# A change to a kernel

A Trainium2 kernel in raw Bass. Each change is traced through the code before it is run; then its result is given, and at the end why.

## The inputs

From the reference program:

~~~python
D_MODEL = 1024
BATCH = 1
SEQ = 256
DEPTH = 1
DEC_BATCH = 1
DEC_SEQ = 1024
PAST_LEN = 256
GRID_W = 64
N_DIR = 2
HG_WIDTH = 512
HG_HEADS = 4
HG_DK = 128
HG_DV = HG_WIDTH // HG_HEADS
HG_CHUNK = 16
LRU_WIDTH = 512
LRU_BLOCKS = 8
LRU_BLOCK = LRU_WIDTH // LRU_BLOCKS
LRU_C = 8.0
CONV_W = 4
CONV_LEFT = 2
D_FF = 4 * D_MODEL
EPS = 1e-6
POS_BASE = 10000.0
HG_QF = N_DIR * HG_HEADS * HG_DK
SPLITS = (HG_QF, 2 * HG_QF, 2 * HG_QF + HG_WIDTH, 2 * HG_QF + 2 * HG_WIDTH,
          2 * HG_QF + 2 * HG_WIDTH + LRU_WIDTH)
IN_COLS = 2 * HG_QF + 2 * HG_WIDTH + 2 * LRU_WIDTH
MIX_WIDTH = HG_WIDTH + LRU_WIDTH
kernel_name = "hybrid_hgrn2_rglru_diffusion_step"
_drawn_inputs = setup_inputs
def setup_inputs(seed: int = 0) -> dict:
    key = jax.random.key(seed)
    ks = jax.random.split(key, 26)
    def nrm(k, shape, s):
        return jax.random.normal(k, shape, jnp.float32) * s
    a8 = jax.random.uniform(ks[20], (DEPTH, N_DIR, LRU_WIDTH), jnp.float32, minval=0.9, maxval=0.999)
    a = a8 ** (1.0 / LRU_C)
    lam = jnp.log(a) - jnp.log1p(-a)
    return {
        'x_prompt': nrm(ks[0], (BATCH, SEQ, D_MODEL), 1.0),
        'x_sample': nrm(ks[1], (DEC_BATCH, DEC_SEQ, D_MODEL), 1.0),
        'c': nrm(ks[2], (DEC_BATCH, D_MODEL), 1.0),
        'state_hgrn': nrm(ks[3], (DEC_BATCH, DEPTH, N_DIR, HG_HEADS, HG_DK, HG_DV), 0.3),
        'state_rglru': nrm(ks[4], (DEC_BATCH, DEPTH, N_DIR, LRU_WIDTH), 0.5),
        'c_ctx': nrm(ks[5], (D_MODEL,), 1.0),
        'w_ada': nrm(ks[6], (DEPTH, D_MODEL, 6 * D_MODEL), 0.5 * D_MODEL ** -0.5),
        'b_ada': nrm(ks[7], (DEPTH, 6 * D_MODEL), 0.02),
        'norm1_gain': 1.0 + nrm(ks[8], (DEPTH, D_MODEL), 0.02),
        'norm2_gain': 1.0 + nrm(ks[9], (DEPTH, D_MODEL), 0.02),
        'w_in': nrm(ks[10], (DEPTH, D_MODEL, IN_COLS), D_MODEL ** -0.5),
        'hg_lb_logits': nrm(ks[11], (DEPTH + 1, N_DIR, HG_HEADS, HG_DK), 0.5),
        'hg_norm_gain': 1.0 + nrm(ks[12], (DEPTH, HG_HEADS, HG_DV), 0.02),
        'conv_w': nrm(ks[13], (DEPTH, CONV_W, LRU_WIDTH), CONV_W ** -0.5),
        'conv_b': nrm(ks[14], (DEPTH, LRU_WIDTH), 0.02),
        'lru_wa': nrm(ks[15], (DEPTH, N_DIR, LRU_BLOCKS, LRU_BLOCK, LRU_BLOCK), LRU_BLOCK ** -0.5),
        'lru_ba': nrm(ks[16], (DEPTH, N_DIR, LRU_WIDTH), 0.02),
        'lru_wx': nrm(ks[17], (DEPTH, N_DIR, LRU_BLOCKS, LRU_BLOCK, LRU_BLOCK), LRU_BLOCK ** -0.5),
        'lru_bx': nrm(ks[18], (DEPTH, N_DIR, LRU_WIDTH), 0.02),
        'lru_lambda': lam,
        'w_out': nrm(ks[21], (DEPTH, MIX_WIDTH, D_MODEL), MIX_WIDTH ** -0.5),
        'w_ff1': nrm(ks[22], (DEPTH, D_MODEL, D_FF), D_MODEL ** -0.5),
        'w_ff2': nrm(ks[23], (DEPTH, D_FF, D_MODEL), D_FF ** -0.5),
        'final_gain': 1.0 + nrm(ks[24], (D_MODEL,), 0.02),
    }
def setup_inputs(seed=0):
    import zlib
    import numpy as np
    out = dict(_drawn_inputs(seed))
    spreads = {}
    factors = {'state_hgrn': 64.0,
     'state_rglru': 3.594,
     'norm1_gain': 3.32,
     'norm2_gain': 18.345,
     'hg_norm_gain': 23.437,
     'lru_ba': 21.96,
     'lru_bx': 8.0,
     'final_gain': 24.529}
    for name, (base, spread) in spreads.items():
        noise = np.random.default_rng([zlib.crc32(name.encode()), seed]).standard_normal(out[name].shape)
        drawn = base * np.exp(spread * noise) if base else spread * noise
        out[name] = __import__('jax').numpy.asarray(drawn.astype(out[name].dtype))
    for name, factor in factors.items():
        out[name] = (out[name] * factor).astype(out[name].dtype)
    return out
~~~

## The kernel

This version passes the check below. Parts that the changes do not touch are left out, as marked.

~~~python
import concourse.bass as bass
from concourse import mybir
from contextlib import ExitStack
F32 = mybir.dt.float32
F32R = mybir.dt.float32r
I32 = mybir.dt.int32
ALU = mybir.AluOpType
ACT = mybir.ActivationFunctionType
P = 128
D_MODEL = 1024
CTX, LAT = 256, 1024
TOKENS = CTX + LAT
GRID_W = 64
KT = D_MODEL // P
IN_BLOCKS, FF_BLOCKS, ADA_BLOCKS = 32, 32, 48
HEADS, DIRS = 4, 2
# ... lines 17 to 21 left out
TOK_BLOCKS = ((0, 256), (256, 512), (768, 512))
# ... lines 23 to 49 left out
def first(i):
    return isinstance(i, int) and i == 0
def is_last(h):
    return isinstance(h, int) and h == HEADS - 1
# ... lines 54 to 56 left out
def exact_product(nc, out, w_hi, w_lo, x_hi, x_lo, start, stop):
    nc.tensor.matmul(out, w_lo, x_hi, start=start, stop=False)
    nc.tensor.matmul(out, w_hi, x_lo, start=False, stop=False)
    return nc.tensor.matmul(out, w_hi, x_hi, start=False, stop=stop)
# ... lines 61 to 68 left out
def modulation_add(nc, g, bank, at_col, first_block, blocks):
    n = 4 * blocks
    return nc.vector.tensor_tensor(
        g.mod[:, ds(first_block, n), :].rearrange("p (j b) c -> p j b c", b=blocks), turned_rows(bank, at_col, blocks),
        g.v("b_ada", first_block, n).rearrange("p (j b) -> p j b", b=blocks).unsqueeze(3).broadcast_to([P, 4, blocks, 2]),
        ALU.add)
def at(nc, name, shape, dtype, kb):
    return nc.alloc_sbuf_tensor_at(name, shape, dtype, offset=AREA + int(kb * KB))
def modulation_and_input(nc, g, a):
    ctx = ExitStack()
    with ctx:
        sem = lambda n: ctx.enter_context(nc.semaphore(n))
# ... lines 81 to 124 left out
        def _(act):
# ... lines 126 to 136 left out
            def spread_rows(b):
                t0, n = TOK_BLOCKS[b]
# ... lines 139 to 158 left out
            act.wait_ge(rstd_all_ready, len(TOK_BLOCKS))
# ... lines 160 to 217 left out
        def _(dve):
# ... lines 219 to 222 left out
            def move(c):
# ... lines 224 to 231 left out
                for r in range(2):
                    row = 2 * (c - CTX_CHUNKS) + r
                    nc.vector.tensor_tensor(
                        x[:, 0:4, c * P + r * GRID_W:c * P + (r + 1) * GRID_W],
                        low[:, :].rearrange("p (f t) -> p f t", f=4)[:, :, r * GRID_W:(r + 1) * GRID_W],
                        pos_r[:, :, row:row + 1].broadcast_to([P, 4, GRID_W]), ALU.add).then_inc(moved, 1)
                nc.vector.tensor_tensor(
                    x[:, 4:8, at_c].rearrange("p f (r c) -> p f r c", r=2),
                    high[:, :].rearrange("p (f r c) -> p f r c", f=4, r=2),
                    pos_c[:, :, :].unsqueeze(2).broadcast_to([P, 4, 2, GRID_W]), ALU.add).then_inc(moved, 1)
# ... lines 242 to 245 left out
            def add_up(c):
                s = c % 2
                dve.wait_ge(squared, c + 1)
                nc.vector.tensor_tensor(sq[:, s, 0:4, :], sq[:, s, 0:4, :], sq[:, s, 4:8, :], ALU.add
# ... lines 250 to 253 left out
                nc.vector.tensor_tensor(sq_sum[:, s, :, :], sq[:, s, 0:2, :], sq[:, s, 2:4, :], ALU.add
# ... lines 255 to 269 left out
            nc.vector.scalar_tensor_tensor(g.amp1[:, :, :], g.mod[:, 8:16, :], 1.0,
                                           g.v("norm1", 0, 8).unsqueeze(2).broadcast_to([P, 8, 2]), ALU.add, ALU.mult
# ... lines 272 to 275 left out
class FirstNorm:
# ... lines 277 to 338 left out
    def first_products(self, pe, banks, signal):
        nc, g, w = self.nc, self.g, self.weights
        def step(s, b, k):
            x_hi, x_lo = self.moving(g.h_hi, k, b), self.moving(g.h_lo, k, b)
            last = exact_product(nc, g.bank[banks[3 * s + b]][:, 0:(CTX + 2, 512, 512)[b]], w.hi[:, s, k * P:(k + 1) * P],
# ... lines 344 to 381 left out
    def __init__(self, nc, name, kb, sem=None, raw_slots=2):
# ... lines 383 to 396 left out
S_SMALL = 8
GATE_BLOCKS = ((0, 1), (2,))
S_TURN = S_LEVELS + 1
EARLY, LATE = (0, 1, 2, 4, 5, 6), (3, 7)
S_EARLY = LEAD
OUT_UNITS = 3 * KT
S_HEAD_SPLIT = S_GATES + 1
S_TILE_SPLIT = S_GATES + 7
# ... lines 405 to 411 stand in the diff
        uses = [("diag",)]
        for l in range(MASKED):
            if l + S_LEVELS == S_TURN:
                uses += [("vt", n) for n in range(3)]
            uses += [("level", l)]
        uses += [("half32",), ("half64", 0), ("half64", 1)]
        uses += [("kt", d, n) for d, n in STATE_ORDER] + [("ds", d, n) for d, n in STATE_ORDER]
        uses += [("out", n) for n in range(3)] + [("sum", n) for n in range(3)]
# ... lines 420 to 438 left out
    def filled(self, ins, name):
        ins.then_inc(self.full[self.bank(name)], 1)
    def read(self, ins, name):
        ins.then_inc(self.free[self.bank(name)], 1)
def state_steps(d, n):
    c0, k = GROUPS[n]
    steps = []
    for c in (range(c0, c0 + k) if d == 0 else reversed(range(c0, c0 + k))):
        if c == (1, 0)[d]:
            steps.append((c, None))
        elif c != (CHUNKS - 1, CTX_CHUNKS)[d]:
            steps.append((c, c + 1 - 2 * d))
    return steps
def unit_bank(h, u):
    return FIRST_BANKS[u] if first(h) and u < 6 else u % 2
# ... lines 454 to 459 stand in the diff
STATE_STEPS = sum(len(state_steps(d, n)) - 1 for d, n in STATE_ORDER)
CONV_N = 7
SERIES = 8
SMALL_STEPS = 4 + 2 + 5 + (SERIES - 1) + 4
class FeedForward:
    SHIFT = slice(CTX, CTX + 2)
    HALF = LAT // 2
    PAIRS = FF_BLOCKS // 2
# ... lines 468 to 560 left out
    def sync_first(self, sp, late_full, late_added):
# ... lines 562 to 564 left out
        sp.wait_ge(late_full, OUT_UNITS)
        for s in range(2):
            sp.dma_start(self.w[1][0][:, s, :], a["w_ff1"][2 + s, :, :]).then_inc(self.w_in[1], 16)
        sp.wait_ge(late_added, OUT_UNITS)
# ... lines 569 to 573 left out
        for t0, n, c in SEGS:
# ... lines 575 to 587 left out
        for i, (t0, n, c) in enumerate(SEGS):
# ... lines 589 to 612 left out
    def sums_of_weights(self, dve, p, q):
# ... lines 614 to 620 left out
        nc.vector.tensor_tensor(s(self.S1), a21, a22, ALU.add).then_inc(self.s_made, 1)
# ... lines 622 to 643 left out
    def context_step(self, q, s, k, bank):
        lo, hi = self.w[q][1], self.w[q][2]
        cols = slice(k * P, (k + 1) * P)
        return exact_product(self.nc, self.g.bank[bank][:, 0:CTX + 2], hi[:, s, cols], lo[:, s, cols],
                             self.h_hi[0][:, k, :], self.h_lo[0][:, k, :], k == 0, k == KT - 1)
    def product(self, i, q):
        (w_hi, w_lo), (x_hi, x_lo) = self.left(i, q), self.right(i)
        for j in range(KT // 2):
            cols = slice(j * P, (j + 1) * P)
            last = exact_product(self.nc, self.bank(i)[:, :], w_hi[:, cols], w_lo[:, cols], x_hi[:, j, :], x_lo[:, j, :],
                                 j == 0, j == KT // 2 - 1)
        return last
    def plain_pair(self, pe, late_added):
# ... lines 657 to 660 left out
        def latent(s, k):
            cols = slice(k * P, (k + 1) * P)
            for b in range(2):
                t = slice(b * self.HALF, (b + 1) * self.HALF)
                last = exact_product(nc, g.bank[self.PLAIN_BANKS[s][b]][:, :], hi[:, s, cols], lo[:, s, cols],
# ... lines 666 to 669 left out
        for k in range(KT):
            pe.wait_ge(self.lo_done, 2 * k + 2)
            if k < KT - 1:
                latent(0, k)
                if k == 0:
                    pe.wait_ge(late_added, OUT_UNITS)
# ... lines 676 to 748 left out
    def finish_block(self, dve, n, i, p, other):
        dve.wait_ge({2: self.full2, 3: self.full3, 4: self.full4, 5: self.full5}[i], p)
        self.nc.vector.tensor_tensor(self.c[n][:, :], self.bank(i)[:, :], other[:, :], ALU.add).then_inc(self.read[n], 1)
# ... lines 752 to 784 left out
        t0 = CTX + (n % 10 - 1) * self.HALF
        sp.dma_start(self.g.hidden[ds(p * 2 + n // 20), :, t0:t0 + self.HALF].rearrange("a p n -> p (a n)"), self.c[n][:, :]
                     ).then_inc(self.stored[n], 16)
    def vector_pair(self, dve, p, q, last=False):
# ... lines 789 to 799 left out
        nc.vector.tensor_tensor(self.u2[:, :], self.bank(6)[:, :], self.p1[:, :], ALU.add).then_inc(self.u2_made, 1)
# ... lines 801 to 805 left out
        nc.vector.tensor_tensor(self.c[12][:, :], self.bank(5)[:, :], self.u2[:, :], ALU.add).then_inc(self.u4_made, 1)
# ... lines 807 to 811 left out
        nc.vector.tensor_tensor(self.c[21][:, :], self.bank(7)[:, :], self.u2[:, :], ALU.add).then_inc(self.u3_made, 1)
# ... lines 813 to 949 left out
    def chunks_of(self, b):
        return range(TOK_BLOCKS[b][0] // P, sum(TOK_BLOCKS[b]) // P)
# ... lines 952 to 988 left out
        for t, t0 in ((self.t_raw[0], CTX), (self.t_raw[2], CTX + self.HALF)):
# ... lines 990 to 1050 left out
    def tensor(self, pe, late_added):
        nc, g = self.nc, self.g
        self.plain_pair(pe, late_added)
# ... lines 1054 to 1058 left out
        def group(n, tiles, following, last=False, between=lambda u: None):
            for u in range(self.UNITS):
                m, b = self.place(u, last)
                t0, tn = TOK_BLOCKS[b]
# ... lines 1063 to 1065 left out
                for i, (f, slot, turn) in enumerate(tiles):
# ... lines 1067 to 1069 left out
                    ins = exact_product(nc, self.unit_bank(u)[:, 0:tn], self.down[slot][2][:, cols], self.down[slot][1][:, cols],
                                        self.hid[slot][2][:, t0:t0 + tn], self.hid[slot][1][:, t0:t0 + tn],
                                        i == 0, i == len(tiles) - 1)
                ins.then_inc(self.unit_full[u % 4], 1)
# ... lines 1074 to 1093 left out
    def vector(self, dve):
# ... lines 1095 to 1142 left out
        def add(n, u, last=False):
            m, b = self.place(u, last)
            t0, tn = TOK_BLOCKS[b]
# ... lines 1146 to 1148 left out
            xs = self.x[:, m, t0:t0 + tn]
            nc.vector.scalar_tensor_tensor(xs, self.unit_bank(u)[:, 0:tn], g.m(40 + m, int(b > 0)), xs, ALU.mult, ALU.add
                                           ).then_inc(self.unit_added[u % 4], 1)
        def group(n, tiles, following):
            hidden_at, down_at = ((13, 15, 17, 19), (3, 6, 9, 21)) if first(n) else ((3, 8, 13, 18), (5, 10, 15, 20))
            for u in range(self.UNITS):
                add(n, u)
# ... lines 1156 to 1162 left out
        def add_sums(i):
            dve.wait_ge(self.y_squared, 2 * i + 2)
            nc.vector.tensor_tensor(self.total[:, i:i + 1], self.sums[:, i, 0:1], self.sums[:, i, 1:2], ALU.add
# ... lines 1166 to 1176 left out
        for u in range(self.UNITS):
            add(len(self.SIZES) - 1, u, True)
# ... lines 1179 to 1190 left out
def small_constants(nc, dve, g, small, done, from_act):
    count = [0]
    def link(ins):
        count[0] += 1
        ins.then_inc(done, 1)
# ... lines 1196 to 1205 left out
    link(vec.tensor_scalar(t(1), t(0), -1.0, 1.0, ALU.mult, ALU.add))
    link(vec.tensor_scalar(t(2), t(0), 1.0, -1.0, ALU.mult, ALU.add))
    dve.wait_ge(from_act, 2)
    link(vec.tensor_scalar(t(9), t(7), 2.0, None, ALU.add))
# ... lines 1210 to 1213 left out
    for n in range(SERIES - 1, 0, -1):
        link(vec.scalar_tensor_tensor(t(13), t(13), 1.0 / (2 * n + 1), t(12), ALU.add, ALU.mult))
    link(vec.scalar_tensor_tensor(t(13), t(13), 1.0, t(11), ALU.add, ALU.mult))
    link(vec.scalar_tensor_tensor(t(13), t(13), 2.0, t(8), ALU.mult, ALU.add))
# ... lines 1218 to 1220 left out
def projections_and_mixers(nc, g, a):
    ctx = ExitStack()
    with ctx:
        ctx.enter_context(nc.cleanup_on_exit())
        sem = lambda n: nc.alloc_semaphore("mx_" + n)
# ... lines 1226 to 1260 left out
        lru_w = buf("lru_w", [P, DIRS, 2, 64], 199.5)
        masks = buf("masks", [P, MASKS, 32], 201.5)
        small = buf("small", [P, 16, 8], 203)
        bias, bias_ready = buf("bias", [P, 2, 2], 203.5), sem("bias_ready")
        early_hi = buf("early_ctx_hi", [P, 6, CTX], 0, F32R), buf("early_lat_hi", [P, 6, LAT], 16, F32R)
        early_lo = buf("early_ctx_lo", [P, 6, CTX], 8, F32R), buf("early_lat_lo", [P, 6, LAT], 48, F32R)
        early_block = lambda t, b: t[1][:, :, 512 * (b - 1):512 * b] if b else t[0][:, :, :]
        out_at = ((104, 114), (72, 76), (40, 44))
# ... lines 1269 to 1275 stand in the diff
        late_lo = [buf("late_lo0", row, at_row(7), F32R), buf("late_lo1", row, at_row(14), F32R)]
        tile_hi = buf("tile_hi", row, at_row(8), F32R)
        lb, one_lb, neg_lb = (small[:, i, :] for i in range(3))
        ada_in, conditioned, rows_ready, rows_turned, mod_done = (
            two("ada_in"), sem("conditioned"), sem("rows_ready"), sem("rows_turned"), sem("mod_done"))
        amp_ready = sem("amp_ready")
        stored = two("stored")
        unit_full, staged = two("unit_full"), two("staged")
# ... lines 1284 to 1300 left out
        out_in = [sem(f"out_in{i}") for i in range(3)]
        out_hi_ready, out_lo_ready = sem("out_hi_ready"), sem("out_lo_ready")
        early_full, early_added, late_full, late_added = (
            sem("early_full"), sem("early_added"), sem("late_full"), sem("late_added"))
# ... lines 1305 to 1309 left out
        def wait_evicted(eng, h, t):
            eng.wait_ge(staged[t % 2], (h * (PER_HEAD // 2) + t // 2) * 3 + 3)
        def qk_count(level):
            return 2 + DIRS * level
        def turns(eng, project, mix, out):
# ... lines 1315 to 1317 left out
            def turn(h, last):
                for u in range(SLOTS):
                    if u >= SLOTS - LEAD:
                        with_step(h, u, last, h, u + LEAD - SLOTS)
                    elif first(h):
# ... lines 1323 to 1325 left out
            for h in range(HEADS):
                turn(h, is_last(h))
            for step in range(LEAD, SLOTS):
                out(step)
                mix(HEADS - 1, step)
        block = ctx.enter_context(nc.Block())
        @block.sync
        def _(sp):
# ... lines 1334 to 1343 left out
            def load_early(b):
                t0, n = TOK_BLOCKS[b]
# ... lines 1346 to 1350 left out
            def load_out(m):
                i = out_slot(m)
                sp.dma_start(out_raw[i][:, :], a["w_out"][m, :, :]).then_inc(out_in[i], 16)
# ... lines 1354 to 1372 left out
            def project(h, u, last):
                load_tiles(h, u)
                if last and u == 22:
# ... lines 1376 to 1379 left out
                    sp.dma_start(out_raw[0][:, :], a["w_out"][0, :, :]).then_inc(out_in[0], 16)
                    sp.wait_ge(head_stored, (HEADS - 1) * 32)
                    sp.wait_ge(tile_stored, (HEADS - 1) * 32)
# ... lines 1383 to 1386 left out
                if u % 3 == 0 and not (first(h) and j == 0):
                    if j + 1 < PER_HEAD:
                        load_modulation(h, j + 1)
                    elif not last:
                        load_modulation(h + 1, 0)
                if u % 3 == 1:
                    if first(h) and j == 0:
                        pass
                    elif j + 2 < PER_HEAD:
                        load_weights(h, j + 2)
                    elif not last:
                        load_weights(h + 1, j + 2 - PER_HEAD)
            def mix(h, step):
# ... lines 1400 to 1431 left out
                if step == SLOTS - 1 and not is_last(h):
                    sp.wait_ge(late_hi_ready, h * 2 + 2)
                    sp.dma_start(g.mix_hi[ds(h + HEADS - 1), :, :].rearrange("a p n -> p (a n)"), tile_hi[:, :].bitcast(F32)
                                 ).then_inc(tile_stored, 16)
                    sp.wait_ge(late_lo_ready, h * 2 + 2)
                    sp.dma_start(g.mix_lo[ds(h + HEADS - 1), :, :].rearrange("a p n -> p (a n)"), late_lo[1][:, :].bitcast(F32)
                                 ).then_inc(tile_stored, 16)
            def out(step):
                if step == LEAD:
                    sp.wait_ge(used[1], IN_BLOCKS // 2)
                    load_early(2)
                    load_out(1)
                if step == LEAD + 2:
                    load_out(2)
                for u in early_units(step):
                    m, b = divmod(u, 3)
                    if u == 3:
# ... lines 1449 to 1457 stand in the diff
                            sp.wait_ge(early_full, 3 * m)
                        load_x(m + 1)
                if step == S_HEAD_SPLIT:
                    sp.wait_ge(head_done, HEADS)
                    for j, k in enumerate(LATE):
                        sp.dma_start(late_raw[:, :, j, :], a["w_out"].rearrange("m p (k n) -> p m k n", k=KT)[:, :, k, :]
                                     ).then_inc(late_in, 16)
            load_modulation(0, 0)
# ... lines 1466 to 1471 left out
            sp.wait_ge(tile_done, HEADS)
            sp.dma_start(a["new_lru"], new_lru[:, :]).then_inc(lru_stored, 16)
            sp.wait_ge(lru_stored, 16)
            sp.wait_ge(last_stored, HEADS * 32)
        @block.scalar
        def _(act):
# ... lines 1478 to 1489 left out
            def project(h, u, last):
                j, b = divmod(u, 3)
                s, i = j % 2, h * (PER_HEAD // 2) + j // 2
                t0, n = TOK_BLOCKS[b]
# ... lines 1494 to 1510 left out
                elif b < 2:
# ... lines 1512 to 1519 left out
                nc.scalar.activation(out, bank[:, 0:n], ACT.Identity, bias=bias[:, s, c:c + 1]).then_inc(staged[s], 1)
                if b == 2 and j in SPILLED:
                    act.wait_ge(staged[s], i * 3 + 3)
# ... lines 1523 to 1536 left out
                if last and u == 22:
                    act.wait_ge(stored[0], HEADS * 32)
# ... lines 1539 to 1551 left out
            def mix(h, step):
# ... lines 1553 to 1566 left out
                if step == S_HALF32:
                    bk.wait_full(act, h, ("half32",))
                    for j in range(4):
                        rows, cols = slice(32 * j, 32 * j + 32), slice(32 * (j ^ 1), 32 * (j ^ 1) + 32)
                        ins = nc.scalar.activation(
                            scores[rows, :, cols], g.bank[bk.bank(("half32",))][rows, 0:CHUNKS * 32].rearrange(
                                "p (c t) -> p c t", t=32), ACT.Copy)
                    bk.read(ins, ("half32",))
                if step == S_HALF64:
                    for part in range(2):
                        bk.wait_full(act, h, ("half64", part))
                        for j in range(2):
                            rows, cols = slice(64 * j, 64 * j + 64), slice(64 * (1 - j), 64 * (1 - j) + 64)
                            ins = nc.scalar.activation(
# ... lines 1581 to 1583 left out
                        bk.read(ins, ("half64", part))
                    bk.wait_read(act, h, ("level", MASKED - 1))
                    for j in range(4):
                        rows = slice(32 * j, 32 * j + 32)
                        ins = nc.scalar.activation(scores[rows, :, rows], diag[rows, :, :], ACT.Copy)
                    ins.then_inc(placed, 1)
# ... lines 1590 to 1593 left out
                if step in (S_OUT, S_OUT2):
                    act.wait_ge(vecs_ready, h * 3 + 3)
                    for n in ((0,), (1, 2))[step - S_OUT]:
                        t0, tn = TOK_BLOCKS[n]
# ... lines 1598 to 1602 left out
                if step == S_SUM:
                    for n, (t0, tn) in enumerate(TOK_BLOCKS):
# ... lines 1605 to 1608 left out
                if S_GATES <= step < S_GATES + 4:
                    d, part = divmod(step - S_GATES, 2)
                    for n in GATE_BLOCKS[part]:
                        t0, tn = TOK_BLOCKS[n]
# ... lines 1613 to 1634 left out
                    act.wait_ge(gap_ready, h * 2 + d + 1)
                    nc.scalar.activation(sq[:, :], sq[:, :], ACT.Sqrt).then_inc(gap_root, 1)
                if step == S_GATES + 6:
                    act.wait_ge(tile_in[T_LG], h * 16 + 16)
                    nc.scalar.activation(lg[:, :], lg[:, :], ACT.Gelu_apprx_tanh).then_inc(lg_ready, 1)
                if step == S_TILE_SPLIT:
                    act.wait_ge(tile_done, h + 1)
                    nc.scalar.activation((late_hi[1] if is_last(h) else tile_hi)[:, :], lg[:, :], ACT.Copy
# ... lines 1643 to 1649 stand in the diff
                    modulation_rows(HEADS - 1)
                if step == LEAD + 2:
# ... lines 1652 to 1658 stand in the diff
                    nc.scalar.activation(late_w_hi[:, :, :, :], late_raw[:, :, :, :], ACT.Copy
                                         ).then_inc(late_w_hi_ready, 1)
            norm.scalar(act)
            turns(act, project, mix, out)
            for s in range(2):
                act.wait_ge(stored[s], HEADS * 32)
        @block.tensor
        def _(pe):
            def blocks(tensor, c, size, j):
                return tensor[:, c * P + size * j:c * P + size * j + size]
            def project(h, u, last):
                j, b = divmod(u, 3)
                s, i = j % 2, h * (PER_HEAD // 2) + j // 2
                t0, n = TOK_BLOCKS[b]
                if not (first(h) and u < 6):
                    if b == 0:
# ... lines 1675 to 1680 stand in the diff
                        pe.wait_ge(staged[1], (i - 1) * 3 + b + 2)
                    for kt in range(KT):
                        ins = exact_product(nc, g.bank[u % 2][:, 0:(CTX + 2, 512, 512)[b]], ring.hi[:, s, kt * P:(kt + 1) * P],
# ... lines 1684 to 1690 stand in the diff
            def modulation(h, j):
                if j == 0 and not first(h):
                    pe.wait_ge(mod_done, h)
                pe.wait_ge(ada_in[j % 2], (h * (PER_HEAD // 2) + j // 2) * 16 + 16)
                condition_rows(nc, g, g.bank[2], ada_raw[:, j % 2, :], j, REST).then_inc(conditioned, 1)
            def turn_rows(h):
                pe.wait_ge(rows_ready, h * 4 + 4)
                for b in range(2):
# ... lines 1699 to 1701 left out
            def transpose(h, name, src, c0, kc):
                bk.wait_free(pe, h, name)
                for c in range(kc):
                    ins = nc.tensor.transpose(g.bank[bk.bank(name)][:, c * P:(c + 1) * P],
                                              src[:, (c0 + c) * P:(c0 + c + 1) * P], g.ident[:, :])
                bk.filled(ins, name)
            def level_scores(h, level):
# ... lines 1709 to 1712 left out
                for c in range(CHUNKS):
                    for j in range(4):
                        queries = in_rows(ROW_Q1, c * P + 32 * j, (2 * size, 16 // size),
                                          ((ROW_Q0 - ROW_Q1) * TOKENS + size, 2), (1, size))
                        ins = nc.tensor.matmul(g.bank[bk.bank(name)][32 * j:32 * j + 32, c * 32:(c + 1) * 32],
                                               blocks(k_mixed, c, 32, j), queries, start=True, stop=True)
                bk.filled(ins, name)
            def mix(h, step):
# ... lines 1721 to 1724 left out
                if step == S_SELF:
# ... lines 1726 to 1728 left out
                    for c in range(CHUNKS):
                        for j in range(4):
                            for d in range(DIRS):
                                ins = nc.tensor.matmul(
                                    g.bank[bk.bank(("diag",))][32 * j:32 * j + 32, c * 32:(c + 1) * 32],
                                    blocks(k[d], c, 32, j), blocks(q[d], c, 32, j), start=(d == 0), stop=(d == 1))
                    bk.filled(ins, ("diag",))
                if S_LEVELS <= step < S_LEVELS + MASKED:
                    level_scores(h, step - S_LEVELS)
                if step == S_HALF32:
                    bk.wait_free(pe, h, ("half32",))
                    pe.wait_ge(qk_ready, h * QK_N + qk_count(MASKED))
                    for c in range(CHUNKS):
                        for j in range(4):
                            d = j % 2
                            ins = nc.tensor.matmul(g.bank[bk.bank(("half32",))][32 * j:32 * j + 32, c * 32:(c + 1) * 32],
                                                   blocks(k[d], c, 32, j), blocks(q[d], c, 32, j ^ 1),
                                                   start=True, stop=True)
                    bk.filled(ins, ("half32",))
                if step == S_HALF64:
                    pe.wait_ge(qk_ready, h * QK_N + qk_count(MASKED + 1))
                    for part in range(2):
                        name = ("half64", part)
                        bk.wait_free(pe, h, name)
                        for c in range(5):
                            for d in range(DIRS):
                                ins = nc.tensor.matmul(g.bank[bk.bank(name)][64 * d:64 * d + 64, c * 64:(c + 1) * 64],
                                                       blocks(k[d], 5 * part + c, 64, d),
                                                       blocks(q[d], 5 * part + c, 64, 1 - d), start=True, stop=True)
                        bk.filled(ins, name)
# ... lines 1759 to 1762 left out
                if step in (S_ADD, S_ADD2):
                    for d, n in (STATE_ORDER[:4], STATE_ORDER[4:])[step - S_ADD]:
# ... lines 1765 to 1768 left out
                        for c in range(kc):
                            ins = nc.tensor.matmul(g.bank[bk.bank(name)][:, c * P:(c + 1) * P], k_tok[d][:, c0 + c, :],
                                                   v_tok[:, c0 + c, :], start=True, stop=True)
                        bk.filled(ins, name)
                if step in (S_OUT, S_OUT2):
                    pe.wait_ge(placed, h + 1)
                    pe.wait_ge(states_in, h * 32 + 32)
                    for n in ((0,), (1, 2))[step - S_OUT]:
# ... lines 1777 to 1780 left out
                        for c in range(kc):
# ... lines 1782 to 1785 left out
                            ins = nc.tensor.matmul(out, state[1][:, c0 + c, :], q[1][:, at_c], start=False, stop=True)
                        bk.filled(ins, name)
                if step == S_SUM:
                    for n, (t0, tn) in enumerate(TOK_BLOCKS):
# ... lines 1790 to 1794 left out
                if S_GATES <= step < S_GATES + 4:
# ... lines 1796 to 1799 left out
                    for n in GATE_BLOCKS[part]:
                        t0, tn = TOK_BLOCKS[n]
                        for ax in range(2):
                            bk.wait_free(pe, h, ("lru", d, ax, n))
                        for ax, half in ((0, 0), (1, 1), (0, 1), (1, 0)):
                            name, rows, cols = ("lru", d, ax, n), slice(64 * ax, 64 * ax + 64), slice(64 * half, 64 * half + 64)
                            ins = nc.tensor.matmul(g.bank[bk.bank(name)][cols, 0:tn], lru_w[rows, d, half, :],
                                                   (xc if ax == half else xc_swapped)[rows, t0:t0 + tn],
                                                   start=True, stop=True)
                            if ax != half:
                                bk.filled(ins, name)
            def out(step):
                for u in early_units(step):
                    m, b = divmod(u, 3)
                    t0, n = TOK_BLOCKS[b]
                    i_out = out_slot(m)
                    if u < 3:
# ... lines 1817 to 1832 stand in the diff
            turns(pe, project, mix, out)
        @block.vector
        def _(dve):
            def project(h, u, last):
                j, b = divmod(u, 3)
                if b == 0 and not (last and j == PER_HEAD - 1) and not (first(h) and j < 2):
                    split_weights(nc, None, dve, h * (PER_HEAD // 2) + (j + 1) // 2, 1 - j % 2, ring)
                if first(h) and u == 0:
                    split_weights(nc, None, dve, 1, 0, ring)
# ... lines 1842 to 1847 left out
                if u in (15, 18):
# ... lines 1849 to 1853 left out
                    for d in ((0,), (1,))[u // 18]:
                        at_h = ds(h + 4 * d)
                        dve.wait_ge(sig_ready, h * 2 + d + 1)
                        nc.vector.tensor_scalar(k[d][:, :], f[d][:, :], neg_lb[:, at_h], one_lb[:, at_h],
                                                ALU.mult, ALU.add).then_inc(kf_ready, 1)
                        nc.vector.tensor_scalar(f[d][:, :], f[d][:, :], one_lb[:, at_h], lb[:, at_h],
                                                ALU.mult, ALU.add).then_inc(kf_ready, 1)
            def modulation_columns(h):
                dve.wait_ge(rows_turned, h + 1)
                modulation_add(nc, g, g.bank[2], REST, 16 + h * PER_HEAD, 2).then_inc(mod_done, 1)
# ... lines 1864 to 1887 left out
            def states(h, order):
                for d, n in order:
# ... lines 1890 to 1895 left out
                    for i, (c, into) in enumerate(todo):
# ... lines 1897 to 1899 left out
                        ins = nc.vector.scalar_tensor_tensor(
                            last_state[d][:, :] if into is None else state[d][:, into, :], state[d][:, c, :],
                            f[d][:, c * P:c * P + 1], g.bank[bk.bank(name)][:, c_in * P:(c_in + 1) * P],
                            ALU.mult, ALU.add)
                        if i == len(todo) - 1:
                            bk.read(ins, name)
                        else:
                            ins.then_inc(state_step, 1)
# ... lines 1908 to 1912 left out
            def convolve(h, taps):
                for tap in taps:
                    if tap == CONV_LEFT:
                        nc.vector.tensor_scalar(xc[:, :], lx[:, :], g.v("conv_w", h + 4 * tap), g.v("conv_b", h),
                                                ALU.mult, ALU.add).then_inc(conv, 1)
# ... lines 1918 to 1920 left out
                    for t0, tn, _ in SEGS:
                        lo, hi = t0 + max(0, -shift), t0 + tn - max(0, shift)
                        nc.vector.scalar_tensor_tensor(xc[:, lo:hi], lx[:, lo + shift:hi + shift],
                                                       g.v("conv_w", h + 4 * tap), xc[:, lo:hi], ALU.mult, ALU.add
                                                       ).then_inc(conv, 1)
            def scan(h, d):
# ... lines 1927 to 1930 left out
                for t0, tn, c in SEGS:
                    view = lambda t: t[:, t0:t0 + tn] if d == 0 else t[:, t0:t0 + tn][:, ::-1]
                    nc.vector.tensor_tensor_scan(view(r[d]), view(dec), view(ig[d]),
                                                 g.v("h0", h + 4 * d) if c else 0.0, ALU.mult, ALU.add
                                                 ).then_inc(scanned, 1)
            def mix(h, step):
# ... lines 1937 to 1950 left out
                if step == S_KEYS:
                    nc.vector.tensor_copy(head_vecs[:, 0:4], g.vecs[:, VEC["ba"]:VEC["ba"] + 16].rearrange(
                        "p (n t) -> p n t", t=HEADS)[:, :, ds(h)].rearrange("p n a -> p (n a)")).then_inc(vecs_ready, 1)
                    nc.vector.tensor_copy(head_vecs[:, 4:5], g.v("hg_gain", h)).then_inc(vecs_ready, 1)
                    nc.vector.tensor_copy(head_vecs[:, 5:9], small[:, 3:5, :].rearrange(
                        "p n (d t) -> p (n d) t", t=HEADS)[:, :, ds(h)].rearrange("p n a -> p (n a)")
# ... lines 1957 to 1968 left out
                if step == S_SPREAD:
                    dve.wait_ge(gate_ready, h + 1)
                    for n, (t0, tn) in enumerate(TOK_BLOCKS):
                        bk.wait_read(dve, h, ("sum", n))
                        nc.vector.reciprocal(root[:, t0:t0 + tn], root[:, t0:t0 + tn]).then_inc(rstd_ready, 1)
                    for n, (t0, tn) in enumerate(TOK_BLOCKS):
# ... lines 1975 to 1989 left out
                if step in (S_GATES + 1, S_GATES + 4):
                    d = (step - S_GATES) // 4
                    dve.wait_ge(lru_exp, h * 6 + 3 * d + 3)
                    nc.vector.scalar_tensor_tensor(sq[:, :], sq[:, :], 1.0, r[d][:, :], ALU.add, ALU.mult
# ... lines 1994 to 2001 left out
                if step == S_GATES + 6:
                    dve.wait_ge(scanned, h * 7 + 6)
                    nc.vector.tensor_tensor(r[0][:, :], r[0][:, :], r[1][:, :], ALU.add).then_inc(scanned, 1)
# ... lines 2005 to 2011 left out
            def out_weights(m):
                i = out_slot(m)
                dve.wait_ge(out_hi_ready, m + 1)
                nc.vector.tensor_tensor(out_lo[i][:, :], out_raw[i][:, :], out_hi[i][:, :].bitcast(F32),
                                        ALU.subtract).then_inc(out_lo_ready, 1)
            def add_to_x(u, bank, added):
                m, b = divmod(u, 3)
                t0, n = TOK_BLOCKS[b]
                xs = g.x[:, m, t0:t0 + n]
                nc.vector.scalar_tensor_tensor(xs, g.bank[bank][:, 0:n], g.m(16 + m, int(b > 0)), xs, ALU.mult, ALU.add
                                               ).then_inc(added, 1)
            def out(step):
                if step == LEAD + 1:
                    modulation_columns(HEADS - 1)
                    dve.wait_ge(mod_done, HEADS)
                    nc.vector.scalar_tensor_tensor(g.amp2[:, :, :], g.mod[:, 32:40, :], 1.0,
                                                   g.v("norm2", 0, 8).unsqueeze(2).broadcast_to([P, 8, 2]),
                                                   ALU.add, ALU.mult).then_inc(amp_ready, 1)
                    dve.wait_ge(amp_ready, 1)
                if step == LEAD + 2:
# ... lines 2032 to 2043 stand in the diff
                                            late_w_hi[:, :, :, :].bitcast(F32), ALU.subtract).then_inc(late_w_lo_ready, 1)
            norm.vector(dve)
            for free in bk.free.values():
                dve.sem_inc(free, 1)
# ... lines 2048 to 2054 stand in the diff
def rest_of_projection_and_feed_forward(nc, g, a, late):
    ctx = ExitStack()
    with ctx:
# ... lines 2058 to 2064 stand in the diff
            ff.sync_first(sp, late_full, late_added)
            ff.sync(sp)
        @block.scalar
        def _(act):
            for m in range(KT):
                act.wait_ge(late_added, 3 * m + 3)
                ff.scalar_row(act, m)
            ff.scalar(act)
        @block.tensor
        def _(pe):
            for u in range(OUT_UNITS):
                m, b = divmod(u, 3)
                t0, n = TOK_BLOCKS[b]
                if u >= len(LATE_BANKS):
                    pe.wait_ge(late_added, u + 1 - len(LATE_BANKS))
                for j in range(2):
                    ins = exact_product(nc, g.bank[LATE_BANKS[u % len(LATE_BANKS)]][:, 0:n], late_w_hi[:, m, j, :],
                                        late_w_lo[:, m, j, :], late_hi[j][:, t0:t0 + n], late_lo[j][:, t0:t0 + n],
                                        j == 0, j == 1)
                ins.then_inc(late_full, 1)
                if b == 2 and m >= 2:
                    ff.square_sums(pe, m - 2)
# ... lines 2087 to 2095 stand in the diff
                                               ALU.mult, ALU.add).then_inc(late_added, 1)
                if b == 2 and m:
                    ff.vector_row(dve, m - 1)
            ff.vector_row(dve, KT - 1)
            ff.vector(dve)
def backbone_step(nc, a):
    g = Ctx()
    low = [BASE]
# ... lines 2104 to 2136 left out
    with ctx:
        g.constants_ready = ctx.enter_context(nc.semaphore("constants_ready"))
        g.bank = [ctx.enter_context(nc.psum_tensor(f"bank{b}", [P, 512], F32)) for b in range(8)]
        sem = lambda n: ctx.enter_context(nc.semaphore(n))
# ... lines 2141 to 2161 left out
def kernel(**inputs):
# ... lines 2163 to 2171 left out
    order = [start + h for h in range(HEADS) for start in starts]
# ... lines 2173 to 2190 left out
    outs = {"y_prompt": (CTX, D_MODEL), "y_sample": (LAT, D_MODEL), "new_hgrn": (DIRS, HEADS, P, P), "new_lru": (P, 8)}
# ... lines 2192 to 2195 left out
    return (got["out_y_prompt"][None], got["out_y_sample"][None], got["out_new_hgrn"][None, None],
            np.ascontiguousarray(got["out_new_lru"].T).reshape(1, 1, DIRS, HEADS * P))
~~~

## The check

Each version is built for the chip and then run in the instruction-level simulator with its race detector on. The run must end, and the outputs must be finite and agree with the reference within bounds. A version can fail by a data race, a semaphore race, a deadlock, NaN or inf, wrong values, a read of memory that it has not written, or a refusal by the build. The simulator fills memory that was never written with NaN and refuses most reads of bytes that still belong to an earlier tile.

## Change 1, to the kernel above

~~~diff
--- before.py
+++ after.py
@@ -405,7 +405,7 @@
 S_LATE_WEIGHTS = S_GATES + 3
 FIRST_BANKS = (0, 1, 3, 4, 5, 6)
 MIX_BANKS = (3, 4, 5, 6, 7)
-LATE_BANKS = (2, 4, 5, 6, 7)
+LATE_BANKS = (4, 5, 6, 7, 2)
 STATE_ORDER = ((0, 0), (1, 0), (0, 1), (1, 2), (0, 2), (1, 1))
 class Banks:
     def __init__(self, sem):
@@ -454,6 +454,8 @@
 def early_units(step):
     n = SLOTS - S_EARLY
     return range(OUT_UNITS * (step - S_EARLY) // n, OUT_UNITS * (step - S_EARLY + 1) // n) if step >= S_EARLY else ()
+def early_bank(u):
+    return u % 2 if u < 4 else (2, 0, 1)[(u - 4) % 3]
 def units_added(step):
     lag = S_HALF64
     return [u for s in {lag + 1: (lag, lag + 1)}.get(step, (step - 1 if step <= lag else step,)) for u in early_units(s)]
@@ -1269,7 +1271,7 @@
         out_hi = [buf(f"out_hi{i}", [P, D_MODEL], hi, F32R) for i, (hi, lo) in enumerate(out_at)]
         out_lo = [buf(f"out_lo{i}", [P, D_MODEL], lo, F32R) for i, (hi, lo) in enumerate(out_at)]
         out_raw = [buf(f"out_raw{i}", [P, D_MODEL], lo) for i, (hi, lo) in enumerate(out_at)]
-        out_slot = lambda m: 2 - m % 2 if m else 0
+        out_slot = lambda m: m % 3
         late_raw, late_w_lo = buf("late_raw", [P, KT, 2, P], at_row(0)), buf("late_w_lo", [P, KT, 2, P], at_row(0), F32R)
         late_w_hi = buf("late_w_hi", [P, KT, 2, P], at_row(0) + 8, F32R)
         late_hi = [buf("late_hi0", row, at_row(6), F32R), buf("late_hi1", row, at_row(4), F32R)]
@@ -1449,9 +1451,9 @@
                         sp.wait_ge(conditioned, IN_BLOCKS)
                         for s in range(2):
                             sp.wait_ge(stored[s], HEADS * 32)
-                    if b == 0 and 2 <= m < KT - 1:
+                    if b == 0 and 1 <= m < KT - 2:
                         sp.wait_ge(early_full, 3 * m)
-                        load_out(m + 1)
+                        load_out(m + 2)
                     if b == 1 and m + 1 < KT:
                         if m:
                             sp.wait_ge(x_in[(m + 1) % 2], (m + 1) // 2 * 16)
@@ -1643,7 +1645,7 @@
                                          ).then_inc(late_hi_ready, 1)
             def out_weights(m):
                 i = out_slot(m)
-                act.wait_ge(out_in[i], (m + 1) // 2 * 16 if m else 16)
+                act.wait_ge(out_in[i], m // 3 * 16 + 16)
                 nc.scalar.activation(out_hi[i][:, :], out_raw[i][:, :], ACT.Copy).then_inc(out_hi_ready, 1)
             def out(step):
                 if step == LEAD:
@@ -1652,7 +1654,7 @@
                     out_weights(1)
                 for u in early_units(step):
                     m, b = divmod(u, 3)
-                    if b == 1 and 1 <= m < KT - 1:
+                    if b == 0 and 1 <= m < KT - 1:
                         out_weights(m + 1)
                 if step == S_LATE_WEIGHTS:
                     act.wait_ge(late_in, 32)
@@ -1675,6 +1677,8 @@
                         pe.wait_ge(lo_ready[s], i + 1)
                     if b == 2:
                         pe.wait_ge(staged[s], i * 3 + 1)
+                    elif first(h) and j == 2:
+                        pe.wait_ge(staged[0], b + 1)
                     elif s == 1:
                         pe.wait_ge(staged[0], i * 3 + b + 2)
                     elif not first(i):
@@ -1684,7 +1688,7 @@
                                             ring.lo[:, s, kt * P:(kt + 1) * P], norm.moving(g.h_hi, kt, b),
                                             norm.moving(g.h_lo, kt, b), kt == 0, kt == KT - 1)
                     ins.then_inc(used[s] if b == 2 else unit_full[b], 1)
-                if u == 0 and not first(h):
+                if u == 1 and not first(h):
                     turn_rows(h - 1)
                 if b == 2 and not (first(h) and j == 0):
                     modulation(h, j)
@@ -1817,16 +1821,20 @@
                         pe.wait_ge(early_in[b], 32)
                     if u < 2:
                         pe.wait_ge(staged[1], IN_BLOCKS // 2 * 3 - 1 + u)
+                    elif u < 4:
+                        pe.wait_ge(early_added, u - 1)
+                    elif u == 4:
+                        pe.wait_ge(mod_done, HEADS)
                     else:
-                        pe.wait_ge(early_added, u - 1)
+                        pe.wait_ge(early_added, u - 2)
                     if b == 0:
                         pe.wait_ge(out_lo_ready, m + 1)
                     for i, k in enumerate(EARLY):
-                        ins = exact_product(nc, g.bank[u % 2][:, 0:n], out_hi[i_out][:, k * P:(k + 1) * P],
+                        ins = exact_product(nc, g.bank[early_bank(u)][:, 0:n], out_hi[i_out][:, k * P:(k + 1) * P],
                                             out_lo[i_out][:, k * P:(k + 1) * P], early_block(early_hi, b)[:, i, :],
                                             early_block(early_lo, b)[:, i, :], i == 0, i == 5)
                     ins.then_inc(early_full, 1)
-                    if u == 0:
+                    if u == 1:
                         turn_rows(HEADS - 1)
             norm.first_products(pe, FIRST_BANKS, lambda s, b: used[s] if b == 0 else unit_full[(0, 0, 1)[b]])
             modulation(0, 0)
@@ -2032,12 +2040,13 @@
                     out_weights(1)
                 for u in units_added(step):
                     m, b = divmod(u, 3)
-                    if b == 1 and 1 <= m < KT - 1:
+                    if b == 0 and 1 <= m < KT - 1:
                         out_weights(m + 1)
                     if b == 0:
                         dve.wait_ge(x_in[m % 2], m // 2 * 16 + 16)
                     dve.wait_ge(early_full, u + 1)
-                    add_to_x(u, u % 2, early_added)
+                    if u < OUT_UNITS - 1:
+                        add_to_x(u, early_bank(u), early_added)
                 if step == S_LATE_WEIGHTS:
                     dve.wait_ge(late_w_hi_ready, 1)
                     nc.vector.tensor_tensor(late_w_lo[:, :, :, :], late_raw[:, :, :, :],
@@ -2048,7 +2057,7 @@
             dve.sem_inc(zeroed, 1)
             dve.wait_ge(const_in, 16)
             turns(dve, project, mix, out)
-            dve.wait_ge(early_added, OUT_UNITS)
+            dve.wait_ge(early_added, OUT_UNITS - 1)
             dve.wait_ge(late_w_lo_ready, 1)
             dve.wait_ge(late_lo_ready, 2 * HEADS)
     return late_w_hi, late_w_lo, late_hi, late_lo
@@ -2058,7 +2067,7 @@
         sem = lambda n: ctx.enter_context(nc.semaphore("ff_" + n))
         ff = FeedForward(nc, g, a, sem)
         late_w_hi, late_w_lo, late_hi, late_lo = late
-        late_full, late_added = sem("late_full"), sem("late_added")
+        late_full, late_added, last_early_added = sem("late_full"), sem("late_added"), sem("last_early_added")
         block = ctx.enter_context(nc.Block())
         @block.sync
         def _(sp):
@@ -2087,9 +2096,15 @@
             ff.tensor(pe, late_added)
         @block.vector
         def _(dve):
+            m, (t0, n) = KT - 1, TOK_BLOCKS[2]
+            xs = g.x[:, m, t0:t0 + n]
+            nc.vector.scalar_tensor_tensor(xs, g.bank[early_bank(OUT_UNITS - 1)][:, 0:n], g.m(16 + m, 1), xs,
+                                           ALU.mult, ALU.add).then_inc(last_early_added, 1)
             for u in range(OUT_UNITS):
                 m, b = divmod(u, 3)
                 t0, n = TOK_BLOCKS[b]
+                if u == OUT_UNITS - 1:
+                    dve.wait_ge(last_early_added, 1)
                 dve.wait_ge(late_full, u + 1)
                 xs = g.x[:, m, t0:t0 + n]
                 nc.vector.scalar_tensor_tensor(xs, g.bank[LATE_BANKS[u % len(LATE_BANKS)]][:, 0:n], g.m(16 + m, int(b > 0)), xs,
~~~

### Trace

1. The hunks in order.
- `LATE_BANKS` becomes `(4, 5, 6, 7, 2)`.
- New `early_bank(u)`: banks 0 and 1 for u < 4, then 2, 0, 1 in turn.
- `out_slot` becomes `m % 3` over `out_hi`, `out_lo` and `out_raw`.
- `load_out(m + 2)` replaces `load_out(m + 1)`, at b == 0 for 1 <= m < 6.
- The scalar wait on `out_in` becomes `m // 3 * 16 + 16`, and `out_weights(m + 1)` moves to b == 0 on the scalar and vector engines.
- `project` gets a looser `staged[0]` wait for h = 0, j = 2.
- `turn_rows` moves from u == 0 to u == 1, in `project` and in `out`.
- The tensor `out` waits change with the three banks.
- The last early add moves into the next function, with `last_early_added`.

2. Do the early banks get freed in time? u=0,1 take banks 0,1; u=2 waits `early_added` 1 and u=3 waits 2. u=4 takes bank 2 and waits `mod_done, HEADS`, so the last `modulation_add` has read the bank. u=5 takes bank 0 and waits 3, so u=2 is added. u=6 takes bank 1 and waits 4 (u=3). u=7 takes bank 2 and waits 5 (u=4). u=12: (8 % 3) = 2 gives bank 1, last used by u=9; its wait is 10, exactly that add. u=23: 19 % 3 = 1 gives bank 0, last used by u=20; its wait is 21. Every reuse from u=5 on is closed by `pe.wait_ge(early_added, u - 2)`.

3. Can u=4 deadlock on `mod_done`? The vector engine runs `modulation_columns(HEADS - 1)` at LEAD + 1, needing `turn_rows(HEADS - 1)`, which the tensor queue issues after u=1, ahead of u=4. u=1 needs only staging and early loads. No cycle appears.

4. Does the looser projection wait hold? u=6 uses bank 0, whose earlier user is unit 0, evicted as `staged[0]` 1; the wait is b + 1 = 1. u=7 uses bank 1, unit 1, wait 2. u=8 uses bank 0 and waits `staged[0]` 4, which is unit 6. u=9 waits 5, unit 7. Closed by `FIRST_BANKS = (0, 1, 3, 4, 5, 6)`. In later heads `turn_rows(h - 1)` after u=1 still precedes `modulation(h, 0)` at b == 2, and that waits `mod_done, h`. The vector step that calls `modulation_columns` in the middle heads is left out.

5. Weight counts: slot 0 holds m=0,3,6 with `out_in` 16, 32, 48; slot 1 holds 1,4,7; slot 2 holds 2,5. Load m=3 comes at u=3 after `early_full` 3, so m=0 is done with; m=6 at u=12 after 12; m=7 at u=15 after 15, with m=4 done. As slots alone, the rotation is ordered.

6. What else lives at slot 0's addresses? `out_at` puts `out_hi[0]` at 104 to 108 KB and `out_raw[0]`/`out_lo[0]` at 114 to 118. Before the change this slot served only m=0. Now it is written again for m=3 and m=6. So the question is who owns those bytes later. `g.x` is read and written by `add_to_x` in this phase, a row of 1280 tokens being 5 KB and eight rows 40 KB.

7. Where can `g.x` be? Its allocation and `at_row` are left out, so it must be placed by space. Per partition there are 224 KB, about 208 usable as the Trainium skill's SBUF page states. The area runs to about 203.5 KB (`bias`), so below `AREA` at most about 20 KB fits, not 40. Within the area, 0 to 80 is taken: early_ctx_hi 0–6, early_ctx_lo 8–14, early_lat_hi 16–40, slot 2 at 40–48, early_lat_lo 48–72, slot 1 at 72–80. The late tensors use rows 0–3, 4, 6, 7, 8 and 14. If row 14 ends just below `lru_w` at 199.5, row 14 starts near 194 and row 0 near 124. That leaves 80 to 124 for `g.x`: 40 KB in 44 KB covers 84 to 120 wherever it starts, slot 0 included. The gap of rows 9–13 holds only 25 KB. This placement is an inference, not a printed line.

8. Do the printed waits agree with it? `load_x(m)` reloads x rows, so x's place was lent out. At u == 3 the sync engine waits `conditioned, IN_BLOCKS` and both `stored`, before `load_x(2)`: the lent buffers include `ada_raw` and the staging buffers. `load_x(m + 1)` also waits `early_full, 3 * m`; for m=1 that is 3, precisely the end of m=0's use of slot 0. A persistent destination row needs no such wait unless weights lay in it. The old `out_slot`, with m=0 alone in slot 0, fits as well.

9. Follow it by hand, x starting at 84 KB: x row 4 is 104–109 and row 6 is 114–119. At u=3 `load_out(3)` fills 114–118; the scalar engine writes `out_hi[0]` at 104–108 for m=3. At u=10 (m=3, b=1) the sync engine waits `early_full, 9`, then `load_x(4)` writes 104–109, while the products of u=9,10,11 read `out_hi[0]`. Nothing orders that DMA against those reads. With x starting at 80, row 4 is 100–105 and still meets 104. Later `out_weights(6)` writes `out_hi[0]` for m=6 over x row 4, and `load_x(6)` at u=16, after `early_full` 15, writes over `out_lo[0]` of m=6, which u=18 to 20 read.

10. Would another placement rescue slot 0? If the rows began lower, near 104, `late_raw` and `late_w_hi` would cover 104 to 120, `late_raw` loaded at `S_HEAD_SPLIT` after `head_done`, with no wait on `early_full` beyond 12. That meets m=6 too. Both placements found collide.

11. The moved last add: bank 0 is not in `LATE_BANKS`; the vector engine still waits `early_full, 24`, and `dve.wait_ge(last_early_added, 1)` precedes the late add to the same x block. The final count 23 matches the adds issued. The banks of `square_sums` are left out. Operands are legal: one PSUM input each.

12. Weighing: banks, counts and ordering of the rotation close. The slot 0 reuse does not: weights for m=3 and m=6 go into bytes that, by the packing, belong to reloaded x rows, and the x load waits only for units before those weights are read. The forecast is an unordered DMA write against tensor reads, with wrong values only behind it. The left-out allocation keeps a remainder of doubt.

Verdict before the run: it fails with a data race (chance of passing: 20 in 100).

### Result

The version failed with a data race.

~~~text
RaceCondition: Single-core race (core 0)
WRITE(x_72) without proper synchronization with prior op READ(mx_out_hi0_527) which is PE instruction #4520, but this WRITE is only synchronized with PE instructions through #4511. The current op is SDMA packets on HWDGE queue of SP (qSPDynamicHW) engines 0,1,2,3,4,5,6,7,8,9,10,11,12,13,14,15 (#175 on engine 0).
Prior Instruction I-6711 :  PE Matmult out=[dt.float32@bank1_set:[[512, 128], [1, 256]]] in=[dt.float32r@mx_early_ctx_hi_523_set:[[1536, 128], [1, 256]], dt.float32r@mx_out_hi0_527_set:[[1024, 128], [1, 128]]] start_tensor_calc=False stop_tensor_calc=False tile_size=(128, 128) tile_position=(0, 0) 
Current Instruction I-831 :  SP DMACopy wait:S[mx_early_full]>=9 out=[dt.float32@x_72_set+5120:[[10240, 128], [1, 1280]]] in=[dt.float32@x_scratch_set+5120:[[10240, 128], [1, 1280]]] queue=qSPDynamicHW mode=Copy oob_is_err=True cce_op=AluOpType.bypass single_packet=False ant_dge_precooked=True  update:S[mx_x_in0]+=16
~~~

## Trying a fix

Step 9 found it: the message's x_72 write at +5120, x row 4, waits mx_early_full>=9 while PE #4520 reads mx_out_hi0_527 on bank 1, m=3. Slot 0 must serve only m=0, because x rows stay live, so a later wait cannot save m=6.

~~~diff
--- before.py
+++ after.py
@@ -1272,5 +1272,5 @@
         out_lo = [buf(f"out_lo{i}", [P, D_MODEL], lo, F32R) for i, (hi, lo) in enumerate(out_at)]
         out_raw = [buf(f"out_raw{i}", [P, D_MODEL], lo) for i, (hi, lo) in enumerate(out_at)]
-        out_slot = lambda m: m % 3
+        out_slot = lambda m: 2 - m % 2 if m else 0
         late_raw, late_w_lo = buf("late_raw", [P, KT, 2, P], at_row(0)), buf("late_w_lo", [P, KT, 2, P], at_row(0), F32R)
         late_w_hi = buf("late_w_hi", [P, KT, 2, P], at_row(0) + 8, F32R)
@@ -1452,7 +1452,7 @@
                         for s in range(2):
                             sp.wait_ge(stored[s], HEADS * 32)
-                    if b == 0 and 1 <= m < KT - 2:
+                    if b == 0 and 2 <= m < KT - 1:
                         sp.wait_ge(early_full, 3 * m)
-                        load_out(m + 2)
+                        load_out(m + 1)
                     if b == 1 and m + 1 < KT:
                         if m:
@@ -1646,5 +1646,5 @@
             def out_weights(m):
                 i = out_slot(m)
-                act.wait_ge(out_in[i], m // 3 * 16 + 16)
+                act.wait_ge(out_in[i], (m + 1) // 2 * 16 if m else 16)
                 nc.scalar.activation(out_hi[i][:, :], out_raw[i][:, :], ACT.Copy).then_inc(out_hi_ready, 1)
             def out(step):
~~~

Slots 1 and 2 alternate after m=0, outside the x rows. `load_out(m + 1)` waits `early_full, 3 * m`, the end of m-1 in that slot; counts reach 64 and 48. The kept b == 0 splits now wait for a load issued in the same unit, which needs only units before 3m, so no cycle appears. The rotation of three banks and the moved last add stay; a fault in the left-out `square_sums` banks could still show. Chance of passing: 82 in 100.

The patched version passed the check.

The pass shows that slots 1 and 2 work with the kept b == 0 splits and three banks; the moved splits alone were not tested, nor was a chip. It cures the race and gives up the third rotating weight slot and the two-ahead load. "Slot 0 must serve only m=0" is too strict: with x placed as in step 9, m=3 could stay had `load_x(4)` waited for `early_full` 12, which was not run; m=6 could not, since x row 4 is live by then.

## Why change 1 failed

With no barrier between, a DMA into bytes that another tensor shares needs a wait covering the last instruction with which an engine other than the DMA's issuer reads them. Before, slot 0 held only m=0, whose last read ends at `early_full` 3, so the wait of `load_x(4)` covered it. The rule comes from the message and the code. The Trainium skill's DMA page puts such ordering in the issuing engine's semaphore wait, so a chip could overwrite weights mid-use and return wrong values.

The trace in hindsight. The forecast was right, and step 9 decided it.

Steps 7 and 8 placed `g.x` by inference, its allocation being left out. The result narrows that: row 4, 20 to 25 KB into x, meets 104 to 108, so x starts between 79 and 88 KB in the frame of `out_at`. Step 10's lower placement is thereby ruled out. The further collisions of step 9, `out_weights(6)` over row 4 and `load_x(6)` over `out_lo[0]`, were not reached; the patched version has neither, since slot 0 ends with m=0.

To carry over. When a change makes a staging slot serve later tiles, check which other buffers share its bytes and whether the wait before their reload covers the slot's new last reader, and whether a later fill of the slot would land on data still live there, not only the rotation's own counts.
